# A change to a kernel

A Trainium2 kernel in raw Bass. Each change is traced through the code before it is run; then its result is given, and at the end why.

## The inputs

From the reference program:

~~~python
D_MODEL = 1024
BATCH = 1
SEQ = 512
DEPTH = 2
DEC_BATCH = 8
DEC_SEQ = 1
PAST_LEN = 256
PAGE_SIZE = 128
N_EVEN = (DEPTH + 1) // 2
N_ODD = DEPTH // 2
H_A = 4
DK_A = 64
DV_A = 2 * DK_A
Q_BLOCK = 128
H_B = 4
DK_B = 64
DV_B = 128
MLSTM_CHUNK = 128
GATE_CAP = 15.0
D_RNN = 1280
N_BLK = 5
BW = D_RNN // N_BLK
CONV_W = 4
LRU_C = 8.0
D_FF = -(-8 * D_MODEL // (3 * 256)) * 256
ALPHA = (2.0 * DEPTH) ** 0.25
BETA = (8.0 * DEPTH) ** -0.25
ALIBI_SLOPES = np.array([2.0 ** (-8.0 * (h + 1) / H_A) for h in range(H_A)], np.float32)
EVEN_SIZES = [H_A * 2 * DK_A, H_A * 2 * DK_A, H_A * DV_A, H_B * DK_B, H_B * DK_B, H_B * DV_B, H_B * DV_B, H_B, H_B]
EVEN_SPLITS = np.cumsum(EVEN_SIZES)[:-1].tolist()
P_EVEN = sum(EVEN_SIZES)
D_MIX_EVEN = H_A * DV_A + H_B * DV_B
kernel_name = "hybrid_diffattn_mlstm_rglru_decoder_step"
~~~

The reference program's inputs, by name, type and shape:

~~~text
x_prompt: float32 [1, 512, 1024]
x_sample: float32 [8, 1, 1024]
cache_k: float32 [1, 20, 128, 4, 2, 64]
cache_v: float32 [1, 20, 128, 4, 128]
state_C: float32 [1, 8, 4, 128, 64]
state_n: float32 [1, 8, 4, 64]
state_m: float32 [1, 8, 4]
state_h: float32 [1, 8, 1280]
state_conv: float32 [1, 8, 3, 1280]
page_table: int32 [8, 2]
c_prompt: float32 [1, 1024]
c_sample: float32 [8, 1024]
w_ada: float32 [2, 1024, 6144]
b_ada: float32 [2, 6144]
ln_g: float32 [2, 2, 1024]
ln_b: float32 [2, 2, 1024]
w_in_even: float32 [1, 1024, 3080]
w_out_even: float32 [1, 1024, 1024]
lam: float32 [1, 4, 64]
attn_norm_g: float32 [1, 128]
mlstm_norm_g: float32 [1, 4, 128]
b_i: float32 [1, 4]
b_f: float32 [1, 4]
w_in_odd: float32 [1, 1024, 2560]
w_out_odd: float32 [1, 1280, 1024]
conv_w: float32 [1, 4, 1280]
conv_b: float32 [1, 1280]
w_a: float32 [1, 5, 256, 256]
b_a: float32 [1, 1280]
w_x: float32 [1, 5, 256, 256]
b_x: float32 [1, 1280]
lru_lambda: float32 [1, 1280]
w_ffn_in: float32 [2, 1024, 5632]
w_ffn_out: float32 [2, 2816, 1024]
~~~

## The kernel

This version passes the check below. Parts that the changes do not touch are left out, as marked.

~~~python
from contextlib import ExitStack
import math
import numpy as np
import concourse.bass as bass
from concourse import mybir
F32 = mybir.dt.float32
F32R = mybir.dt.float32r
I32 = mybir.dt.int32
ACT = mybir.ActivationFunctionType
ALU = mybir.AluOpType
AX = mybir.AxisListType
P = 128
D = 1024
KD = D // P
SEQ = 512
NS = 8
HALF = 256
HS = NS // 2
HT = HALF + HS
H = 4
DK = 64
DV = 128
# ... lines 23 to 33 left out
BIG = 1e30
# ... lines 35 to 47 stand in the diff
    c[:, C_ID:C_ID + P] = np.eye(P)
# ... lines 49 to 58 left out
    c[:, C_DROW:C_DROW + 256] = (256 - np.arange(256))[None, :]
# ... lines 60 to 65 stand in the diff
    for b in range(8):
        for h in range(H):
# ... lines 68 to 73 left out
def plan():
    st, use, order = {}, {}, []
    def one(*keys):
        for key in keys:
            use[key] = one.g
            one.g += 1
    one.g = 0
    def stage(name, n, k, m, uses):
        s = Stage(name, n, k, m, uses)
        s.c0, s.g0 = stage.c, one.g
# ... lines 84 to 87 left out
        st[name] = s
# ... lines 89 to 93 left out
    for d in range(FIRST):
        one(("mod", d))
        if d >= 1:
            one(("sel", d - 1))
    one(("sel", FIRST - 1))
    stage("ein", 12, 8, 256, 2)
# ... lines 100 to 108 stand in the diff
        one(("bkv", i))
    one("acol", "gs", ("bc", 0), ("S", 0), ("qb", 0), ("qb", 1))
    for s in range(STEPS):
# ... lines 112 to 121 left out
        if d < NBLK:
            one(("mod", d))
        if s < 15:
# ... lines 125 to 131 stand in the diff
        if s == 6:
# ... lines 133 to 135 left out
        if s == 7:
# ... lines 137 to 146 stand in the diff
    for t in range(8):
        one(("rb", t))
    stage("eout", 4, 8, 256, 2)
    one(("ln", 0, 0), ("ln", 0, 1))
    def ffn(l):
        for hf in range(2):
# ... lines 153 to 157 left out
        st[name] = Stage(name, 5, k, 256, uses)
        st[name].chunks, st[name].groups = [], []
# ... lines 160 to 167 left out
        st[name].c0, st[name].g0 = st[name].chunks[0], st[name].groups[0][0]
# ... lines 169 to 174 left out
def trunk(nc, a, o):
    st, use, order = plan()
# ... lines 177 to 201 left out
    with ExitStack() as ctx:
        def sb(name, shape, dt=F32):
            return ctx.enter_context(nc.sbuf_tensor(name, shape, dt))
        def sem(name):
            return ctx.enter_context(nc.semaphore(name))
# ... lines 207 to 212 left out
        cn = sb("cn", [P, C_END])
# ... lines 214 to 228 left out
        sml = sb("sml", [P, 64])
# ... lines 230 to 234 left out
        ident = cn[:, C_ID:C_ID + P]
# ... lines 236 to 240 left out
        smp = nc.alloc_sbuf_tensor_at("smp", [P, 20, NS], F32, offset=base)
# ... lines 242 to 262 left out
        def am(name, shape, off, dt=F32):
            n = 4
            for x in shape[1:]:
                n *= x
            assert base + O_M + off + n <= 229368, name
            return at(name, shape, O_M + off, dt)
        vtok = am("vtok", [P, 4, 512], 0)
        bkv = am("bkv", [P, 4, 768], 8192)
        ktok = am("ktok", [P, 4, 512], 20480)
# ... lines 272 to 276 left out
        rowc = am("rowc", [P, 2, SEQ], 30720)
# ... lines 278 to 282 left out
        R = am("R", [P, 136], 35968)
# ... lines 284 to 290 left out
        sm8 = am("sm8", [P, 96], 38944)
# ... lines 292 to 294 left out
        cgain = am("cgain", [P, 32], 40096)
        rows = am("rows", [P, 6, 2, HT], 40448)
        cmd = am("cmd", [P, 4, P], 40448)
# ... lines 298 to 303 stand in the diff
        Sb = [at(f"Sb{i}", [P, 2, 512], 8 * HTB + i * 4096) for i in range(2)]
        cm = at("cm", [P, 512], 19 * HTB)
        pvrow = [at(f"pvrow{i}", [P, 512], (5 + i) * HTB) for i in range(2)]
        def slot(name, shape, i, off):
            return nc.alloc_sbuf_tensor_at(name, shape, F32, offset=split_at + 4 * (SLOT * i + off))
        WH0, WH1, WL0, WL1 = 0, 1, NSPLIT, NSPLIT + 1
        sqA = [slot("sqA0", [P, 512], WH0, 0), am("sqA1", [P, 512], 57216)]
        Pq, Sc = slot("Pq", [P, 257], WH0, 512), slot("Sc", [P, NPG, 64], WH0, 776)
        np8, ctmp = slot("np8", [P, 512], WH0, 904), slot("ctmp", [P, 256], WH0, 1416)
# ... lines 313 to 319 stand in the diff
        wbl = at("wbl", [P, 1408], O_L + 7 * HTB + 2048, F32R)
        wr = [[at(f"wr{i}{j}", [P, SLOT], off, F32R) for j, off in enumerate(offs)]
              for i, offs in enumerate(((25088, 33280), (4160, 12480)))]
# ... lines 323 to 346 left out
        freed = [sem(f"psum_freed{i}") for i in range(NGRP)]
# ... lines 348 to 362 left out
        h_ready, hhi_ready, hlo_ready = sem("h_ready"), sem("hhi_ready"), sem("hlo_ready")
# ... lines 364 to 370 stand in the diff
        kw_ready, pb_ready, smax_ready, w_ready = sem("kw_ready"), sem("p_ready"), sem("smax_ready"), sem("w_ready")
# ... lines 372 to 376 left out
        s_out, rss_ready, sq_rows, root_ready, r_ready = sem("sample_out"), sem("rss_ready"), sem("sq_rows"), sem("root_ready"), sem("r_ready")
# ... lines 378 to 387 left out
        def ps(g):
            return psum[g % NGRP]
# ... lines 390 to 413 left out
        def wait_filled(eng, g):
            eng.wait_ge(filled, g + 1)
        def free(ins, g):
            ins.then_inc(freed[g % NGRP], 1)
        def chain(eng, s):
            n = [0]
            def link(ins):
                n[0] += 1
                ins.then_inc(s, 1)
                eng.wait_ge(s, n[0])
            return link
        landed = {}
        def settled(eng, s, n=1):
            landed[s] = landed.get(s, 0) + n
            eng.wait_ge(s, landed[s])
# ... lines 429 to 456 left out
        def raw_free(sp, gc, it=None):
# ... lines 458 to 461 left out
            if is_ada(old):
# ... lines 463 to 466 left out
                else:
                    wait_filled(sp, use[("mod", d)])
# ... lines 469 to 471 left out
        def _(sp):
            def load(s, c, it=None):
                gc = s.chunks[c]
                slot = gc % NRAW
                raw_free(sp, gc, it)
                v = weight_view(s)
                if s.name[:2] == "fi":
                    src = v[bass.ds(c + it * NRAW, 1)].rearrange("a p k g m -> (a p) k g m") if it is not None else v[c]
                    dst = raw[slot][:].rearrange("p (k g m) -> p k g m", k=8, g=2)
                    for g in range(2):
                        sp.dma_start(dst[:, :, g], src[:, :, g]).then_inc(raw_loaded[slot], 16)
                else:
# ... lines 484 to 486 left out
                    sp.dma_start(dst[:, 0:kh], src[:, 0:kh]).then_inc(raw_loaded[slot], 16)
                    sp.dma_start(dst[:, kh:], src[:, kh:]).then_inc(raw_loaded[slot], 16)
            sp.dma_start(cn[:, 0:C_MASK], a["consts"][:, 0:C_MASK]).then_inc(consts_loaded, 16)
            sp.dma_start(xtok[:], a["x_prompt"][0].rearrange("(b p) d -> p b d", p=P)).then_inc(x_loaded, 16)
            for s in order:
# ... lines 492 to 512 left out
                turn = s.c0 > 0 and is_ada(s.c0 - 1) != is_ada(s.c0)
# ... lines 514 to 526 left out
                if s.c0 == 0:
                    sp.dma_start(cn[:, C_MASK:], a["consts"][:, C_MASK:]).then_inc(tables_loaded, 16)
# ... lines 529 to 545 left out
        def _(pool):
# ... lines 547 to 581 left out
            def load_page(i, what, b):
                for g in range(NPG):
                    pg = pool.value_load(pgt[0:1, 2 * b + g:2 * b + g + 1], min_val=0, max_val=NPOOL - 1)
                    src = a[what][0][bass.ds(pg, 1)]
                    src = src.rearrange("a p h j d -> (a p) (h j d)" if what == "cache_k" else "a p h d -> (a p) (h d)")
# ... lines 587 to 592 stand in the diff
            settled(pool, d_cleared)
# ... lines 594 to 601 left out
            for tb in range(4):
                g = use[("kv", tb)]
                pool.wait_ge(freed[g % NGRP], g // NGRP + 1)
                pool.dma_start(o["k_prompt"][0, 0, tb].rearrange("t h j d -> t (h j d)"), ktok[:, tb]).then_inc(kv_stored, 16)
# ... lines 606 to 608 left out
            for h in range(H):
                pool.dma_start(expm[32 * h + 1:32 * h + 8:2], rowc[h:h + 1, 1].rearrange("e (i q) -> e i q", i=4)).then_inc(m_spread, 16)
            pool.wait_ge(stok_ready, 2)
            pool.dma_start(o["k_sample"][0].rearrange("b t h j d -> (b t) (h j d)"), stok[0:NS, 512:1024]).then_inc(tokens_stored, 16)
            pool.dma_start(o["v_sample"][0].rearrange("b t h d -> (b t) (h d)"), stok[0:NS, 1024:1536]).then_inc(tokens_stored, 16)
            def masked_max(h):
# ... lines 615 to 618 left out
                pool.tensor_tensor(cmd[:], cm[:].rearrange("p (i q) -> p i q", i=4),
                                   cn[:, C_MASK:C_MASK + P].unsqueeze(1).broadcast_to([P, 4, P]), ALU.add).then_inc(cmd_ready, 1)
# ... lines 621 to 627 left out
            for s_ in range(STEPS):
# ... lines 629 to 634 left out
                if s_ == 7:
# ... lines 636 to 639 left out
                    pool.dma_start(o["m_sample"][0], sm8[0:NS, 0:4]).then_inc(sample_stored, 16)
                    pool.dma_start(o["n_sample"][0].rearrange("b h k -> b (h k)"), np8[0:NS, 256:512]).then_inc(sample_stored, 16)
                if s_ == 8:
                    pool.wait_ge(cgain_ready, 1)
                    C4 = Cs[:].rearrange("p b (h k) -> p b h k", h=H)
                    for b in range(NS):
                        ins = pool.tensor_tensor(C4[:, b], C4[:, b], cgain[:, 4 * b:4 * b + 4].unsqueeze(2).broadcast_to([P, H, DK]),
# ... lines 647 to 656 stand in the diff
                                   Cs[:].rearrange("p b (h k) -> p (b h) k", h=H)).then_inc(sample_stored, 16)
# ... lines 658 to 663 left out
            pool.wait_ge(tokens_stored, 32)
            pool.wait_ge(sample_stored, 48)
            pool.wait_ge(kv_stored, 64)
# ... lines 667 to 763 left out
        def middle_act(act, link, hi):
            act.wait_ge(tables_loaded, 16)
            act.wait_ge(evac, 24)
# ... lines 767 to 790 stand in the diff
                free(nc.scalar.activation(bkv[:, tb], ps(g)[:].rearrange("p a b -> p (a b)")[:, 0:768], ACT.Identity), g)
# ... lines 792 to 799 left out
            def decay(k):
# ... lines 801 to 808 left out
                nc.scalar.activation(Ex[quarter][:, 0:P], cmd[:, quarter], ACT.Exp, scale=-1.0, bias=bias).then_inc(ex_ready, 1)
# ... lines 810 to 842 left out
            def head_out(h):
# ... lines 844 to 848 left out
                nc.scalar.activation(sqM[:], num, ACT.Square).then_inc(sqm_ready, 1)
# ... lines 850 to 856 stand in the diff
                act.wait_ge(freed[g % NGRP], g // NGRP + 1)
# ... lines 858 to 862 left out
            def past_row(p):
                g = use[("pv8", p)]
                wait_filled(act, g)
                if p >= 2:
# ... lines 867 to 873 stand in the diff
            head_rows(0)
            act.wait_ge(kv_stored, 64)
# ... lines 876 to 878 left out
            for s_ in range(STEPS):
# ... lines 880 to 884 left out
                if s_ == 4:
                    act.wait_ge(dve_q, 5)
                    nc.scalar.activation(sm8[0:NS, 16:24], sm8[0:NS, 16:24], ACT.Exp).then_inc(act_q, 1)
# ... lines 888 to 895 stand in the diff
                    outputs(s_ - 2)
                if s_ == 8:
                    act.wait_ge(dve_q, 6)
                    nc.scalar.activation(Pq[0:64], Pq[0:64], ACT.Exp, bias=t32[0:64, 0, 0:1],
                                         accum_out=t32[0:64, 0, 1:2]).then_inc(act_q, 1)
# ... lines 901 to 907 left out
# ... lines 908 to 913 stand in the diff
                    for hf in range(2):
                        ins = nc.scalar.activation(rsS[:, 4:8, hf * HS:(hf + 1) * HS], proj[:, 16:20, hf, HALF:HT], ACT.Square)
# ... lines 916 to 924 stand in the diff
            settled(act, root_ready)
            act.wait_ge(stored, 16 * count["middle"])
            for t in range(8):
                g = use[("rb", t)]
                act.wait_ge(freed[g % NGRP], g // NGRP + 1)
                nc.scalar.activation(MH[:, t], mxb[t % 2][:], ACT.Identity).then_inc(mix_hi, 1)
                settled(act, mix_hi)
        @block.scalar
        def _(act):
            link = chain(act, act_step)
            def hi(c):
                if c >= n_chunks or is_ada(c):
                    return
                s = chunk_stage[c]
                act.wait_ge(raw_loaded[c % NRAW], 32 * (c // NRAW + 1))
                where = place.get(c)
                if where == "r0":
                    act.wait_ge(mix_lo, 8)
                elif where in ("u0", "bg", "u1"):
                    before = st["oing"] if s.name == "oout" else st["fi" + s.name[2:]]
                    wait_filled(act, chunk_last_use(before.chunks[-1]))
                if in_u(c):
                    for src, high, _ in u_pieces(c, int(where[1])):
                        ins = nc.scalar.activation(high, src, ACT.Identity)
                    ins.then_inc(hi_done, 1)
                    settled(act, hi_done)
                    return
                if where is not None:
                    f = chunk_floats(c)
                    nc.scalar.activation(flat(c)[0][:, 0:f], raw[c % NRAW][:, 0:f], ACT.Identity).then_inc(hi_done, 1)
                    settled(act, hi_done)
                    return
                w = pair_index[c]
                if w >= NSPLIT:
                    wait_filled(act, chunk_last_use(pair_chunks[w - NSPLIT]))
                if s.name == "gate":
                    src = raw[c % NRAW][:, 0:64].rearrange("p (k g m) -> p k g m", k=8, g=2)
                    dst = whi[w % 2][:, 0:1024].rearrange("p (k g m) -> p k g m", k=8, m=32)[:, :, 0:2, 0:4]
                    ins = nc.scalar.activation(dst, src, ACT.Identity)
                else:
                    f = chunk_floats(c)
                    ins = nc.scalar.activation(whi[w % 2][:, 0:f], raw[c % NRAW][:, 0:f], ACT.Identity)
                ins.then_inc(hi_done, 1)
                settled(act, hi_done)
# ... lines 969 to 981 left out
            def split_u0():
                for t in range(KD):
# ... lines 984 to 988 left out
                    nc.scalar.activation(UH[:, t], ub[t % 2][:], ACT.Identity).then_inc(uhi_ready, 1)
# ... lines 990 to 1002 left out
            def ln_mean(r, hf):
                g = use[("ln", r, hf)]
                act.wait_ge(sums_filled, 2 * r + hf + 1)
                nc.scalar.activation(mu[:, hf], ps(g)[:, 0, 0:HT], ACT.Identity).then_inc(mu_ready, 1)
# ... lines 1007 to 1013 left out
            def high_sample(r, hf):
                act.wait_ge(us_ready, 2 * r + hf + 1)
                nc.scalar.activation(UH[:, :, hf, HALF:HT], us[:, hf], ACT.Identity).then_inc(us_hi, 1)
# ... lines 1017 to 1065 left out
            def outputs():
# ... lines 1067 to 1077 left out
                nc.scalar.activation(ysamp[0:NS, 512:1024], ps(g)[0:NS, 1], ACT.Identity).then_inc(y_act, 1)
                settled(act, y_act)
            def ffn(l):
                for hf in range(2):
                    s = st[f"fi{l}{hf}"]
                    for c in range(s.n):
# ... lines 1084 to 1098 left out
                        nc.scalar.activation(HH[:, c], hb[c % 2][:], ACT.Identity).then_inc(hhi_ready, 1)
# ... lines 1100 to 1110 left out
            nc.scalar.activation(sp8[:, 1], sp8[:, 1], ACT.Exp, scale=-1.0).then_inc(act_q, 1)
            settled(act, act_q)
            act.wait_ge(dve_q, 2)
            nc.scalar.activation(lamr[0:1, 258:260], lamr[0:1, 256:258], ACT.Exp).then_inc(act_q, 1)
            settled(act, act_q)
            act.wait_ge(act_q, 2)
            nc.scalar.activation(sp8[:, 1], sp8[:, 1], ACT.Ln, bias=1.0).then_inc(act_q, 1)
# ... lines 1118 to 1132 left out
            def high_xc(t):
                act.wait_ge(cv_ready, t + 1)
                nc.scalar.activation(XH[:, t], xc[:, t], ACT.Identity).then_inc(xch, 1)
# ... lines 1136 to 1171 left out
            def high_y(t):
                act.wait_ge(y_ready, t + 1)
                nc.scalar.activation(YH[:, t], xc[:, t], ACT.Identity).then_inc(yhi_ready, 1)
# ... lines 1175 to 1261 left out
        def middle_dve(dve, link, lo, block_rows, block_select, scale_and_shift, gate_plus_one):
            v = nc.vector
            dve.wait_ge(tables_loaded, 16)
            v.tensor_copy(smp[:, 0:20].rearrange("p t (a b) -> p t a b", a=2), proj[:, 0:20, :, HALF:HT]).then_inc(smp_ready, 1)
            settled(dve, smp_ready)
            v.tensor_scalar(sml[0:4, 8:9], bgi[0:4, 0:1], 1.0 / 15.0, None, ALU.mult).then_inc(dve_q, 1)
# ... lines 1268 to 1272 left out
            link(v.tensor_scalar(rows[0:4, 2], x_f, -1.0, None, ALU.mult))
            v.tensor_tensor(rows[0:4, 2], rows[0:4, 2], x_f, ALU.max).then_inc(dve_q, 1)
# ... lines 1275 to 1289 stand in the diff
                                          ALU.mult, ALU.max))
            link(v.tensor_tensor(rowc[0:4, 1].rearrange("p (a b) -> p a b", a=2), tok(rows[0:4, 3]),
                                 rowc[0:4, 0].rearrange("p (a b) -> p a b", a=2), ALU.add))
            link(v.tensor_copy(rows[0:4, 5, 0, 0:8].rearrange("p (a b) -> p a b", a=2), smpl(rows[0:4, 0])))
            v.tensor_copy(rows[0:4, 5, 0, 8:16].rearrange("p (a b) -> p a b", a=2), smpl(x_f)).then_inc(rows_ready, 1)
            settled(dve, rows_ready)
            for d in range(FIRST, FIRST + EARLY):
# ... lines 1297 to 1302 stand in the diff
                free(v.tensor_copy(stok[0:NS, i * 1024:(i + 1) * 1024], ps(g)[0:NS].rearrange("p a b -> p (a b)")), g)
                dve.wait_ge(freed[g % NGRP], g // NGRP + 1)
                v.memset(sml[:, 10:11], 0.0).then_inc(stok_ready, 1)
# ... lines 1306 to 1349 left out
            def state_keys(h):
# ... lines 1351 to 1353 left out
                v.tensor_tensor(kw[:], bkv[:, :, 512 + h * DK:512 + (h + 1) * DK],
                                wl[:].unsqueeze(2).broadcast_to([P, 4, DK]), ALU.mult).then_inc(kw_ready, 1)
                settled(dve, kw_ready)
            def past_products(b):
# ... lines 1358 to 1361 left out
                v.tensor_tensor(K, K, ps(g)[:, 0:1, :].broadcast_to([P, NPG, 512]), ALU.mult).then_inc(prod_ready, 1)
# ... lines 1363 to 1373 left out
            sel8 = cn[0:NS, C_SEL:C_SEL + 1024].rearrange("p (b m) -> p b m", b=8)
            q_, k_ = stok[0:NS, 1536:1792], stok[0:NS, 1792:2048]
            w8, g8 = sm8[0:NS, 16:20], sm8[0:NS, 20:24]
# ... lines 1377 to 1382 stand in the diff
                    link(v.tensor_reduce(sm8[0:NS, 40 + 4 * i:44 + 4 * i], np8[0:NS, 256:512].rearrange("p (r d) -> p r d", d=DK),
# ... lines 1384 to 1386 left out
                v.scalar_tensor_tensor(Comb[0:64], cn[0:64, C_COMB + 32:C_COMB + 64], neglam[0:64, 0:1],
                                       cn[0:64, C_COMB:C_COMB + 32], ALU.mult, ALU.add).then_inc(comb_ready, 1)
                settled(dve, comb_ready)
            def sample_gates():
# ... lines 1391 to 1394 left out
                v.tensor_tensor(sm8[0:NS, 20:24], sm8[0:NS, 4:8], sm8[0:NS, 0:4], ALU.subtract).then_inc(dve_q, 1)
# ... lines 1396 to 1401 left out
            def pack_states():
                dve.wait_ge(act_q, 9)
# ... lines 1404 to 1413 left out
                v.tensor_tensor(pack[:, 12:16], g8, sm8[0:NS, 56:60], ALU.mult).then_inc(pack_ready, 1)
# ... lines 1415 to 1419 left out
            def spread_pack():
# ... lines 1421 to 1424 left out
                v.tensor_copy(cgain[:].rearrange("p (b h) -> p b h", h=H), pks[:, :, 0:4]).then_inc(cgain_ready, 1)
# ... lines 1426 to 1442 left out
            def state_values():
                g = use["mv"]
                wait_filled(dve, g)
                dve.wait_ge(tokens_stored, 32)
                free(v.tensor_copy(stok[0:NS, 1024:1536], ps(g)[0:NS, 0]), g)
                dve.wait_ge(freed[g % NGRP], g // NGRP + 1)
            def past_probabilities():
                dve.wait_ge(act_q, 10)
# ... lines 1451 to 1461 left out
            def past_out(p):
                g = use[("turn", p)]
                wait_filled(dve, g)
                c0 = HALF + 2 * (p % 2)
                free(v.tensor_tensor(proj[:, 0:4, p // 2, c0:c0 + 2], ps(g)[:, 0, 0:8].rearrange("p (h e) -> p h e", h=H),
                                     t32[:, 0].rearrange("p (h b) -> p h b", h=H)[:, :, 2 * p:2 * p + 2], ALU.add), g)
                dve.wait_ge(freed[g % NGRP], g // NGRP + 1)
# ... lines 1469 to 1477 left out
            def state_sums(p):
# ... lines 1479 to 1489 left out
                v.memset(sml[:, 10:11], 0.0).then_inc(c_new, 1)
                settled(dve, c_new)
            for s_ in range(STEPS):
# ... lines 1493 to 1506 left out
                if s_ == 10:
                    past_weights()
# ... lines 1509 to 1516 stand in the diff
                    weights(s_ - 1)
                if s_ < 16:
                    decayed(s_)
                    if quarter == 3:
# ... lines 1521 to 1527 stand in the diff
                if s_ == 0:
# ... lines 1529 to 1539 left out
                if s_ == 9:
# ... lines 1541 to 1547 stand in the diff
                        if hf == 0:
# ... lines 1549 to 1560 stand in the diff
            link(v.tensor_tensor(x, x, proj[:, 20:24, :, HALF:HT], ALU.mult))
            dve.wait_ge(den_ready, H)
            dve.wait_ge(expm_ready, 1)
            link(v.tensor_tensor(Dn[:], Dn[:], expm[:], ALU.max))
            link(v.scalar_tensor_tensor(Dn[:], Dn[:], EPS, Dn[:], ALU.mult, ALU.mult))
# ... lines 1566 to 1571 stand in the diff
            for hh in range(H):
                rr = slice(32 * hh, 32 * hh + 8)
                ins = v.tensor_scalar(R[rr, P:P + 8], ps(g)[rr, 1, 0:8], EPS, None, ALU.add)
            free(ins, g)
# ... lines 1576 to 1584 stand in the diff
                dve.wait_ge(mix_hi, t + 1)
                v.tensor_tensor(ML[:, t], mxb[t % 2][:], MH[:, t].bitcast(F32), ALU.subtract).then_inc(mix_lo, 1)
                settled(dve, mix_lo)
            for t in range(8):
# ... lines 1589 to 1595 left out
                dve.wait_ge(freed[g % NGRP], g // NGRP + 1)
# ... lines 1597 to 1602 stand in the diff
            v = nc.vector
            def lo(c):
                if c >= n_chunks or is_ada(c):
                    return
                s = chunk_stage[c]
                w = split_index[c]
                dve.wait_ge(hi_done, w + 1)
                if in_u(c):
                    for src, high, low in u_pieces(c, int(place[c][1])):
                        ins = v.tensor_tensor(low, src, high.bitcast(F32), ALU.subtract)
                    ins.then_inc(lo_done, 1)
                    dve.wait_ge(lo_done, w + 1)
                    return
                if s.name == "gate":
                    src = raw[c % NRAW][:, 0:64].rearrange("p (k g m) -> p k g m", k=8, g=2)
                    vh = flat(c)[0][:, 0:1024].rearrange("p (k g m) -> p k g m", k=8, m=32)[:, :, 0:2, 0:4]
                    vl = flat(c)[1][:, 0:1024].rearrange("p (k g m) -> p k g m", k=8, m=32)[:, :, 0:2, 0:4]
                    ins = v.tensor_tensor(vl, src, vh.bitcast(F32), ALU.subtract)
                else:
                    f = chunk_floats(c)
                    wh, wl_ = flat(c)
                    ins = v.tensor_tensor(wl_[:, 0:f], raw[c % NRAW][:, 0:f], wh[:, 0:f].bitcast(F32), ALU.subtract)
                ins.then_inc(lo_done, 1)
                dve.wait_ge(lo_done, w + 1)
# ... lines 1627 to 1652 left out
            def decay_and_lambda():
# ... lines 1654 to 1664 left out
                dve.wait_ge(act_q, 3)
# ... lines 1666 to 1676 left out
            def block_select(d):
                g = use[("sel", d)]
                wait_filled(dve, g)
                l, r0 = d // 12, 4 * (d % 12)
                b = bT[:, l * 48 + r0:l * 48 + r0 + 4].unsqueeze(2).broadcast_to([P, 4, 9])
                free(v.tensor_tensor(modT[l][:, r0:r0 + 4], ps(g)[:, 0, 0:36].rearrange("p (r c) -> p r c", c=9), b, ALU.add), g)
                dve.wait_ge(freed[g % NGRP], g // NGRP + 1)
# ... lines 1684 to 1686 left out
            def gate_plus_one(l, j):
                gt = part(2 * l + j, 2)
                link(v.tensor_scalar(gt, gt, 1.0, None, ALU.add))
            def scale_and_shift(q):
                r = q - 1
                link(v.tensor_scalar(G9[:, q], part(q, 1), 1.0, None, ALU.add))
                if r < 0:
                    link(v.tensor_copy(B9[:, q], part(q, 0)))
                else:
                    lb = lnT[:, :, 4 + r:5 + r].broadcast_to([P, KD, 9])
                    lg = lnT[:, :, r:r + 1].broadcast_to([P, KD, 9])
                    link(v.tensor_tensor(B9[:, q], G9[:, q], lb, ALU.mult))
                    link(v.tensor_tensor(B9[:, q], B9[:, q], part(q, 0), ALU.add))
                    link(v.tensor_tensor(G9[:, q], G9[:, q], lg, ALU.mult))
# ... lines 1701 to 1769 left out
            def ln_rstd(r, hf):
                dve.wait_ge(sd_ready, 2 * r + hf + 1)
                v.reciprocal(rstd[:, hf], tv[:, hf]).then_inc(rstd_ready, 1)
# ... lines 1773 to 1869 left out
            for c in range(s.n):
                for m in range(2):
                    t, g = 2 * c + m, s.g0 + 2 * c + m
                    wait_filled(dve, g)
                    scale = 0.125 if t < 4 or 12 <= t < 14 else 1.0
# ... lines 1875 to 1877 left out
                v.memset(sml[:, 5:6], 0.0).then_inc(evac, 2)
# ... lines 1879 to 1989 left out
            for i, key in enumerate(("osA", "osB")):
# ... lines 1991 to 1997 left out
                v.memset(sml[:, 7:8], 0.0).then_inc(out_ready, 1)
# ... lines 1999 to 2016 left out
        def middle_pe(pe, begin, done, block_products, block_turn):
# ... lines 2018 to 2021 left out
# ... lines 2022 to 2036 stand in the diff
# ... lines 2037 to 2057 left out
            T.transpose(ps(g)[0:NS, 0, 0:4], rows[0:4, 5, 0, 0:8], ident[0:4, 0:4])
            done(T.transpose(ps(g)[0:NS, 0, 4:8], rows[0:4, 5, 0, 8:16], ident[0:4, 0:4]))
# ... lines 2060 to 2066 stand in the diff
                begin(g)
# ... lines 2068 to 2116 left out
            def pv(u):
# ... lines 2118 to 2122 left out
                for kb in range(i + 1):
                    ins = T.matmul(ps(g)[:, 0, 0:P], vtok[:, kb, h * DV:(h + 1) * DV], wTb[u % 2][:, kb * P:(kb + 1) * P],
                                   start=(kb == 0), stop=(kb == i))
                done(ins)
# ... lines 2127 to 2142 stand in the diff
                g = use["st"]
# ... lines 2144 to 2162 left out
            def past_values(p):
                g = use[("pv8", p)]
                begin(g)
                pe.wait_ge(wts_ready, 1)
                for e in range(2):
                    pe.wait_ge(past_loaded[e], 32 * (4 + p + 1))
                    for pg in range(NPG):
                        j = 32 * (2 * e + pg)
                        ins = T.matmul(ps(g)[j:j + 32, 0], wTs[:, pg], page[e][:, pg], start=True, stop=True)
                done(ins)
            def past_turn(p):
                g = use[("turn", p)]
                begin(g)
                gv = use[("pv8", p)]
                pe.wait_ge(freed[gv % NGRP], gv // NGRP + 1)
                for h in range(H):
                    ins = T.matmul(ps(g)[:, 0, 2 * h:2 * h + 2], pvrow[p % 2][:, h * DV:(h + 1) * DV],
                                   cn[:, C_PV + 8 * p + 2 * h:C_PV + 8 * p + 2 * h + 2], start=True, stop=True)
                done(ins)
            def outer(p):
                g = use[("oc", p)]
                begin(g)
# ... lines 2185 to 2191 stand in the diff
                begin(g)
# ... lines 2193 to 2212 left out
            for s_ in range(STEPS):
# ... lines 2214 to 2223 left out
                if d < NBLK:
                    block_products(d)
                if s_ < 15:
# ... lines 2227 to 2233 stand in the diff
                if s_ == 6:
# ... lines 2235 to 2239 left out
                    state_values()
# ... lines 2241 to 2250 stand in the diff
            pe.wait_ge(r_ready, 1)
            for t in range(8):
# ... lines 2253 to 2266 stand in the diff
            T = nc.tensor
# ... lines 2268 to 2270 left out
            def done(ins, n=1):
                ins.then_inc(filled, n)
# ... lines 2273 to 2420 left out
            def block_products(d):
                g = use[("mod", d)]
                begin(g)
                s = st["ada0" if d < FIRST else "adaB"]
                for e in range(2):
                    gc = s.c0 + 2 * (d - (0 if d < FIRST else FIRST)) + e
                    pe.wait_ge(raw_loaded[gc % NRAW], 32 * (gc // NRAW + 1))
                    for k in range(4):
                        for j in range(4):
                            w0 = k * 512 + j * P
                            ins = T.matmul(ps(g)[32 * j:32 * j + 32, 0, 0:P], cF[:, 4 * e + k], raw[gc % NRAW][:, w0:w0 + P],
                                           start=(e == 0 and k == 0), stop=(e == 1 and k == 3))
                    if e == 0:
                        ins.then_inc(half_done, 1)
                done(ins)
# ... lines 2436 to 2488 left out
            def turn(hf, k0, k1, first=False):
# ... lines 2490 to 2523 left out
    arrays, ins = {}, {}
# ... lines 2525 to 2527 left out
        ins[name] = nc.dram_tensor(f"in_{name}", arr.shape, mybir.dt.from_np(arr.dtype), kind="ExternalInput").ap()
# ... lines 2529 to 2532 left out
~~~

## The check

Each version is built for the chip and then run in the instruction-level simulator with its race detector on. The run must end, and the outputs must be finite and agree with the reference within bounds. A version can fail by a data race, a semaphore race, a deadlock, NaN or inf, wrong values, a read of memory that it has not written, or a refusal by the build. The simulator fills memory that was never written with NaN and refuses most reads of bytes that still belong to an earlier tile.

## Change 1, to the kernel above

~~~diff
--- before.py
+++ after.py
@@ -35,13 +35,14 @@
 EPS = 1e-5
 NRAW, NSPLIT, NGRP = 4, 2, 4
 SLOT = 2048
-STEPS, NBLK, FIRST, EARLY = 18, 24, 4, 4
+STEPS, NBLK, FIRST, EARLY = 18, 24, 4, 3
+PAST_AT, TURN_AT = {10: 0, 12: 1, 13: 2, 15: 3}, {11: 0, 13: 1, 14: 2, 16: 3}
 MIX = [("oinx", 0), ("oinx", 1), ("oinx", 2), ("wax", 0), ("oinx", 3), ("wax", 1), ("oinx", 4), ("wax", 2), ("oing", 0),
        ("oing", 1), ("wax", 3), ("wax", 4), ("oing", 2), ("oing", 3), ("oing", 4)]
 NEARLY = 6
 C_ID, C_ADA, C_MASK, C_DIST, C_SEL, C_COMB, C_SLOPE, C_DROW = 0, 128, 168, 296, 808, 1832, 1896, 1897
-C_SELV, C_ONE, C_PV = 2154, 2218, 2282
-C_END = 2314
+C_SELV, C_ONE, C_PV, C_HEAD = 2154, 2218, 2282, 2314
+C_END = 2318
 def constants():
     c = np.zeros((P, C_END), np.float32)
     i = np.arange(P)
@@ -60,6 +61,8 @@
     for r in range(9):
         for j in range(4):
             c[32 * j + r, C_ADA + 9 * j + r] = 1.0
+    for h in range(H):
+        c[32 * h:32 * h + 32, C_HEAD + h] = 1.0
     for t in range(8):
         c[:, C_SELV + 8 * t + t] = 1.0 / DV
         c[:, C_ONE + 8 * t + t] = 1.0
@@ -100,9 +103,11 @@
     stage("gate", 1, 8, 128, 1)
     one("lam")
     stage("adaB", 2 * (NBLK - FIRST), 4, 512, 0)
-    for i in range(EARLY):
-        one(("kv", i), ("mod", FIRST + i))
-        if i >= 1:
+    for i in range(4):
+        one(("kv", i))
+        if i < EARLY:
+            one(("mod", FIRST + i))
+        if 1 <= i <= EARLY:
             one(("sel", FIRST + i - 1))
     one("stokA", "stokB")
     for i in range(4):
@@ -125,7 +130,7 @@
             one(("S", s + 1))
         if 1 <= s < 17:
             one(("T", s - 1))
-        if d <= NBLK:
+        if s >= 1 and d <= NBLK:
             one(("sel", d - 1))
         if s < 6:
             one(("qb", s + 2))
@@ -137,10 +142,10 @@
             one("st", "mv")
         if s == 9:
             one("wT", ("oc", 0))
-        if 11 <= s <= 14:
-            one(("turn", s - 11))
-        if 10 <= s <= 13:
-            one(("pv8", s - 10))
+        if s in TURN_AT:
+            one(("turn", TURN_AT[s]))
+        if s in PAST_AT:
+            one(("pv8", PAST_AT[s]))
         if s == 12:
             one(("oc", 1))
     one(("rms", 3))
@@ -298,6 +303,7 @@
         sqM = am("sqM", [P, 512], 42496)
         Wb = [am(f"Wb{i}", [P, 512], 44960 + i * 2048) for i in range(2)]
         wTb = [am(f"wTb{i}", [P, 512], 49056 + i * 2048) for i in range(2)]
+        R4 = am("R4", [P, H, 136], 44960)
         CN = am("CN", [P, H, P], 53152)
         st8 = [am(f"st8{i}", [P, 8], 55200 + i * 32) for i in range(2)]
         modrow = am("modrow", [P, 2, P], 56192)
@@ -313,7 +319,7 @@
         Cs = slot("Cs", [P, NS, 256], WH1, 0)
         page = [slot(f"page{i}", [P, NPG, 512], WL0, i * 1024) for i in range(2)]
         stok = slot("stok", [P, 2048], WL1, 0)
-        outer_k = [slot(f"outer_k{i}", [P, 512], WL1, i * 512) for i in range(2)]
+        outer_k = [stok[:, i * 512:(i + 1) * 512] for i in range(2)]
         MH, ML = at("MH", [P, 8, 2, HT], O_U, F32R), at("ML", [P, 8, 2, HT], O_U + 8 * HTB, F32R)
         mxb = [at(f"mxb{i}", [P, 2, HT], (8 + i) * HTB) for i in range(2)]
         wbh = nc.alloc_sbuf_tensor_at("wbh", [P, 1408], F32R, offset=CN0 + C_MASK * 4)
@@ -364,7 +370,7 @@
         evac = sem("proj_evacuated")
         act_q, dve_q = sem("act_answer"), sem("dve_ask")
         lam_ready, smp_ready, rows_ready, stok_ready = sem("lam_ready"), sem("smp_ready"), sem("rows_ready"), sem("stok_ready")
-        kv_stored, tokens_stored, sample_stored = sem("kv_stored"), sem("tokens_stored"), sem("sample_stored")
+        kv_stored, zeroed, tokens_stored, sample_stored = sem("kv_stored"), sem("zeroed"), sem("tokens_stored"), sem("sample_stored")
         past_loaded = [sem(f"past_loaded{i}") for i in range(2)]
         state_loaded, state_n_loaded, m_spread, d_cleared = (sem(n) for n in ("state_loaded", "state_n_loaded", "m_spread", "d_cleared"))
         cmd_ready, ex_ready, wl_ready = sem("cmd_ready"), sem("ex_ready"), sem("wl_ready")
@@ -587,6 +593,8 @@
                     pool.dma_start(page[i][:, g], src).then_inc(past_loaded[i], 16)
             pool.memset(R[:], 1.0).then_inc(d_cleared, 1)
             settled(pool, d_cleared)
+            pool.memset(sm8[:], 0.0).then_inc(d_cleared, 1)
+            settled(pool, d_cleared)
             pool.memset(Dn[:], 0.0).then_inc(d_cleared, 1)
             settled(pool, d_cleared)
             pool.memset(expm[:], 0.0).then_inc(d_cleared, 1)
@@ -647,10 +655,11 @@
                                                  ALU.mult)
                     ins.then_inc(c_scaled, 1)
                     settled(pool, c_scaled)
-                if 11 <= s_ <= 13:
-                    wait_filled(pool, use[("pv8", s_ - 11)])
+                if s_ in (11, 13, 14):
+                    p = TURN_AT[s_]
+                    wait_filled(pool, use[("pv8", p)])
                     for e in range(2):
-                        load_page(e, "cache_v", 2 * (s_ - 10) + e)
+                        load_page(e, "cache_v", 2 * (p + 1) + e)
                 if s_ == 14:
                     pool.wait_ge(c_new, 2)
                     pool.dma_start(o["C_sample"][0].rearrange("b h v k -> v (b h) k"),
@@ -767,24 +776,33 @@
             nc.scalar.activation(proj[:, 20:24], proj[:, 20:24], ACT.Sigmoid).then_inc(act_q, 1)
             settled(act, act_q)
             act.wait_ge(act_q, 4)
+            def token_rows(tb):
+                g = use[("kv", tb)]
+                wait_filled(act, g)
+                link(nc.scalar.activation(ktok[:, tb], ps(g)[:, 0], ACT.Identity))
+                free(nc.scalar.activation(vtok[:, tb], ps(g)[:, 1], ACT.Identity), g)
+                act.wait_ge(freed[g % NGRP], g // NGRP + 1)
             g = use_gate
             wait_filled(act, g)
             act.wait_ge(dve_q, 3)
             nc.scalar.activation(rows[0:4, 0], ps(g)[0:4, :, 0:HT], ACT.Tanh, scale=1.0 / 15.0,
                                  bias=sml[0:4, 8:9]).then_inc(act_q, 1)
             settled(act, act_q)
+            zeros = cn[:, C_DIST:C_DIST + 512]
+            nc.scalar.activation(rowc[:, 0], zeros, ACT.Copy, scale=0.0).then_inc(zeroed, 1)
+            settled(act, zeroed)
+            token_rows(0)
             act.wait_ge(dve_q, 4)
             nc.scalar.activation(rows[0:4, 2], rows[0:4, 2], ACT.Exp, scale=-1.0).then_inc(act_q, 1)
             settled(act, act_q)
             act.wait_ge(act_q, 6)
             nc.scalar.activation(rows[0:4, 2], rows[0:4, 2], ACT.Ln, bias=1.0).then_inc(act_q, 1)
             settled(act, act_q)
-            for tb in range(4):
-                g = use[("kv", tb)]
-                wait_filled(act, g)
-                link(nc.scalar.activation(ktok[:, tb], ps(g)[:, 0], ACT.Identity))
-                free(nc.scalar.activation(vtok[:, tb], ps(g)[:, 1], ACT.Identity), g)
-                act.wait_ge(freed[g % NGRP], g // NGRP + 1)
+            nc.scalar.activation(stok[:, 0:1536].rearrange("p (a b) -> p a b", a=3), zeros.unsqueeze(1).broadcast_to([P, 3, 512]),
+                                 ACT.Copy, scale=0.0).then_inc(zeroed, 1)
+            settled(act, zeroed)
+            for tb in range(1, 4):
+                token_rows(tb)
             for tb in range(4):
                 g = use[("bkv", tb)]
                 wait_filled(act, g)
@@ -850,7 +868,7 @@
                 settled(act, sqm_ready)
                 nc.scalar.activation(tok(proj[:, 16 + h]), num.rearrange("p (a b) -> p a b", a=2), ACT.Identity).then_inc(num_ready, 1)
                 settled(act, num_ready)
-                act.wait_ge(d_cleared, 2)
+                act.wait_ge(d_cleared, 3)
                 nc.scalar.activation(Dn[32 * h:32 * h + 8], ps(g)[32 * h:32 * h + 8, 1, 0:P], ACT.Abs).then_inc(den_ready, 1)
                 settled(act, den_ready)
                 free(nc.scalar.activation(CN[:, h], ps(g)[:, 1, P:2 * P], ACT.Identity), g)
@@ -867,7 +885,7 @@
                     wait_filled(act, use[("turn", p - 2)])
                 free(nc.scalar.activation(pvrow[p % 2][:], ps(g)[:, 0], ACT.Identity), g)
                 act.wait_ge(freed[g % NGRP], g // NGRP + 1)
-            act.wait_ge(d_cleared, 3)
+            act.wait_ge(d_cleared, 4)
             act.wait_ge(m_spread, 64)
             nc.scalar.activation(expm[:], expm[:], ACT.Exp, scale=-1.0).then_inc(expm_ready, 1)
             settled(act, expm_ready)
@@ -888,8 +906,8 @@
                     settled(act, act_q)
                     nc.scalar.activation(sm8[0:NS, 24:28], sm8[0:NS, 0:4], ACT.Exp, scale=-1.0).then_inc(act_q, 1)
                     settled(act, act_q)
-                if 11 <= s_ <= 14:
-                    past_row(s_ - 11)
+                if s_ in TURN_AT:
+                    past_row(TURN_AT[s_])
                 if s_ in (7, 11, 15):
                     square_rows((s_ - 7) // 4)
                 if s_ >= 2:
@@ -908,6 +926,10 @@
                 if s_ < 16 and quarter == 0:
                     state_weights(h)
                 if s_ == 16:
+                    act.wait_ge(tokens_stored, 32)
+                    act.wait_ge(sample_stored, 48)
+                    hi(st["eout"].c0)
+                if s_ == 17:
                     act.wait_ge(s_out, 1)
                     for hf in range(2):
                         nc.scalar.activation(rsS[:, 0:4, hf * HS:(hf + 1) * HS], proj[:, 0:4, hf, HALF:HT], ACT.Square)
@@ -916,9 +938,6 @@
                     ins.then_inc(rss_ready, 1)
                     settled(act, rss_ready)
                     link(nc.scalar.activation(sml[:, 12:13], epsc[:], ACT.Sqrt))
-                    act.wait_ge(tokens_stored, 32)
-                    act.wait_ge(sample_stored, 48)
-                    hi(st["eout"].c0)
             hi(st["eout"].c0 + 1)
             act.wait_ge(sq_rows, 1)
             nc.scalar.activation(R[:], R[:], ACT.Sqrt).then_inc(root_ready, 1)
@@ -1275,15 +1294,18 @@
             settled(dve, dve_q)
             dve.wait_ge(dve_q, 4)
             link(v.tensor_scalar(x_f, x_f, 0.0, None, ALU.min))
+            dve.wait_ge(act_q, 5)
+            free(v.tensor_copy(sml[0:1, 11:12], ps(g)[0:1, 0, 0:1]), g)
+            dve.wait_ge(freed[g % NGRP], g // NGRP + 1)
+            link(v.tensor_scalar(rows[0:4, 0], rows[0:4, 0], 15.0, None, ALU.mult))
             dve.wait_ge(act_q, 7)
-            free(v.tensor_scalar(rows[0:4, 0], rows[0:4, 0], 15.0, None, ALU.mult), g)
-            dve.wait_ge(freed[g % NGRP], g // NGRP + 1)
             link(v.tensor_tensor(x_f, x_f, rows[0:4, 2], ALU.subtract))
             one_row = ones[0:4, 0:1].broadcast_to([4, HALF])
             for hf in range(2):
                 ini = 0.0 if hf == 0 else rows[0:4, 3, 0, HALF - 1:HALF]
                 link(v.tensor_tensor_scan(rows[0:4, 3, hf, 0:HALF], one_row, x_f[:, hf, 0:HALF], ini, ALU.mult, ALU.add))
             link(v.tensor_tensor(tok(rows[0:4, 4]), tok(rows[0:4, 0]), tok(rows[0:4, 3]), ALU.subtract))
+            dve.wait_ge(zeroed, 1)
             for hf in range(2):
                 ini = 0.0 if hf == 0 else rowc[0:4, 0, HALF - 1:HALF]
                 link(v.tensor_tensor_scan(rowc[0:4, 0, hf * HALF:(hf + 1) * HALF], one_row, rows[0:4, 4, hf, 0:HALF], ini,
@@ -1297,6 +1319,8 @@
                 block_rows(d)
                 if d > FIRST:
                     block_select(d - 1)
+            block_select(FIRST + EARLY - 1)
+            dve.wait_ge(zeroed, 2)
             for i, key in enumerate(("stokA", "stokB")):
                 g = use[key]
                 wait_filled(dve, g)
@@ -1377,6 +1401,7 @@
             bv = smp[:, 16:20].rearrange("p h b -> p b h")
             bc = lambda x: x.unsqueeze(2).broadcast_to([NS, H, DK])
             def own_scores():
+                dve.wait_ge(d_cleared, 4)
                 for i in range(2):
                     link(v.tensor_tensor(np8[0:NS, 256:512], stok[0:NS, 256 * i:256 * (i + 1)], stok[0:NS, 512 + 256 * i:768 + 256 * i],
                                          ALU.mult))
@@ -1509,8 +1534,8 @@
                     state_sums(0)
                 if s_ == 13:
                     state_sums(1)
-                if 12 <= s_ <= 15:
-                    past_out(s_ - 12)
+                if s_ - 1 in TURN_AT:
+                    past_out(TURN_AT[s_ - 1])
                 if s_ < 16:
                     maxima(s_)
                 if 1 <= s_ < 17:
@@ -1521,7 +1546,7 @@
                         state_keys(h)
                 if d < NBLK:
                     block_rows(d)
-                if d <= NBLK:
+                if s_ >= 1 and d <= NBLK:
                     block_select(d - 1)
                 if s_ <= 6:
                     past_sums(s_ + 1)
@@ -1541,7 +1566,11 @@
                     past_probabilities()
                 if s_ == 10:
                     outer_keys(1)
-                if s_ == 15:
+                if s_ == 9:
+                    gate_plus_one(0, 0)
+                    scale_and_shift(1)
+                    gate_plus_one(0, 1)
+                if s_ == 17:
                     hv = hS[:].rearrange("p (b h) -> p b h", h=H)
                     for hf in range(2):
                         ins = v.tensor_copy(proj[:, 16:20, hf, HALF:HT], hv[:, hf * HS:(hf + 1) * HS].rearrange("p b h -> p h b"))
@@ -1549,12 +1578,6 @@
                             link(ins)
                     ins.then_inc(s_out, 1)
                     settled(dve, s_out)
-            gate_plus_one(0, 0)
-            scale_and_shift(1)
-            gate_plus_one(0, 1)
-            for j in range(2):
-                scale_and_shift(2 + j)
-                gate_plus_one(1, j)
             lo(st["eout"].c0)
             dve.wait_ge(rss_ready, 1)
             x = proj[:, 16:20, :, HALF:HT]
@@ -1566,6 +1589,7 @@
             g = use[("rms", 2)]
             dve.wait_ge(freed[g % NGRP], g // NGRP + 1)
             link(v.tensor_tensor(R[0:96, 0:P], R[0:96, 0:P], Dn[0:96], ALU.add))
+            lo(st["eout"].c0 + 1)
             g = use[("rms", 3)]
             wait_filled(dve, g)
             v.tensor_tensor(R[96:104, 0:P], ps(g)[96:104, 0, 0:P], Dn[96:104], ALU.add)
@@ -1576,9 +1600,10 @@
             dve.wait_ge(freed[g % NGRP], g // NGRP + 1)
             v.memset(sml[:, 10:11], 0.0).then_inc(sq_rows, 1)
             settled(dve, sq_rows)
-            lo(st["eout"].c0 + 1)
             dve.wait_ge(root_ready, 1)
-            v.reciprocal(R[:], R[:]).then_inc(r_ready, 1)
+            link(v.reciprocal(R[:], R[:]))
+            v.tensor_tensor(R4[:], R[:].unsqueeze(1).broadcast_to([P, H, 136]),
+                            cn[:, C_HEAD:C_HEAD + H].unsqueeze(2).broadcast_to([P, H, 136]), ALU.mult).then_inc(r_ready, 1)
             settled(dve, r_ready)
             dve.wait_ge(gated, H)
             def low_mixed(t):
@@ -1597,6 +1622,9 @@
                 if t >= 1:
                     low_mixed(t - 1)
             low_mixed(7)
+            for j in range(2):
+                scale_and_shift(2 + j)
+                gate_plus_one(1, j)
         @block.vector
         def _(dve):
             link = chain(dve, dve_step)
@@ -2022,15 +2050,16 @@
             begin(use["lam"])
             pe.wait_ge(lam_ready, 1)
             done(T.matmul(ps(use["lam"])[:, 0, 0:1], ones[0:1, :], neglr[0:1], start=True, stop=True))
-            pe.wait_ge(evac, 24)
+            pe.wait_ge(evac, 12)
             for tb in range(4):
                 g = use[("kv", tb)]
                 begin(g)
                 for i in range(8):
                     ins = T.transpose(ps(g)[:, i // 4, (i % 4) * P:(i % 4 + 1) * P], blk(4 + i, tb), ident)
                 done(ins)
-                block_products(FIRST + tb)
-                if tb >= 1:
+                if tb < EARLY:
+                    block_products(FIRST + tb)
+                if 1 <= tb <= EARLY:
                     block_turn(FIRST + tb - 1)
             pe.wait_ge(smp_ready, 1)
             for key, first in (("stokA", 0), ("stokB", 8)):
@@ -2060,7 +2089,7 @@
             def head_rows(h):
                 g = use[("bc", h)]
                 begin(g)
-                done(T.matmul(ps(g)[:, 0], cn[0:4, C_SEL + h * P:C_SEL + (h + 1) * P], rowc[0:4, 0], start=True, stop=True))
+                done(T.matmul(ps(g)[:, 0], cn[:, C_SEL + h * P:C_SEL + (h + 1) * P], rowc[:, 0], start=True, stop=True))
             def head_scores(h, s_):
                 p0 = 64 * (h % 2)
                 g = use[("mS", h, s_)]
@@ -2127,16 +2156,16 @@
             def query_rows(b):
                 g = use[("qb", b)]
                 begin(g)
-                pe.wait_ge(stok_ready, 2)
-                sel = cn[0:NS, C_SEL + b * P:C_SEL + (b + 1) * P]
-                T.matmul(ps(g)[:, 0], sel, stok[0:NS, 0:512], start=True, stop=True)
-                done(T.matmul(ps(g)[:, 1, 0:256], sel, stok[0:NS, 1536:1792], start=True, stop=True))
+                for i, t in enumerate((0, 1, 2, 3, 12, 13)):
+                    ins = T.matmul(ps(g)[:, i // 4, (i % 4) * P:(i % 4 + 1) * P], smp[:, t, b:b + 1].broadcast_to([P, P]), ident,
+                                   start=True, stop=True)
+                done(ins)
             def spread_pack():
                 g = use["pk"]
                 begin(g)
                 pe.wait_ge(pack_ready, 1)
                 for b in range(NS):
-                    ins = T.matmul(ps(g)[:, 0, 16 * b:16 * b + 16], cn[0:NS, C_SEL + b * P:C_SEL + (b + 1) * P], sm8[0:NS, 64:80],
+                    ins = T.matmul(ps(g)[:, 0, 16 * b:16 * b + 16], cn[:, C_SEL + b * P:C_SEL + (b + 1) * P], sm8[:, 64:80],
                                    start=True, stop=True)
                 done(ins)
             def past_scores():
@@ -2185,7 +2214,7 @@
                 pe.wait_ge(outer_ready, p + 1)
                 for e in range(2):
                     h = 2 * p + e
-                    ins = T.matmul(ps(g)[:, e], stok[0:NS, 1024 + h * DV:1024 + (h + 1) * DV], outer_k[e][0:NS], start=True, stop=True)
+                    ins = T.matmul(ps(g)[:, e], stok[:, 1024 + h * DV:1024 + (h + 1) * DV], outer_k[e][:], start=True, stop=True)
                 done(ins)
             def square_sums(h):
                 g = use[("rms", h)]
@@ -2227,7 +2256,7 @@
                     scores(s_ + 1)
                 if 1 <= s_ < 17:
                     transposes(s_ - 1)
-                if d <= NBLK:
+                if s_ >= 1 and d <= NBLK:
                     block_turn(d - 1)
                 if s_ < 6:
                     query_rows(s_ + 2)
@@ -2241,10 +2270,10 @@
                 if s_ == 9:
                     past_weights()
                     outer(0)
-                if 11 <= s_ <= 14:
-                    past_turn(s_ - 11)
-                if 10 <= s_ <= 13:
-                    past_values(s_ - 10)
+                if s_ in TURN_AT:
+                    past_turn(TURN_AT[s_])
+                if s_ in PAST_AT:
+                    past_values(PAST_AT[s_])
                 if s_ == 12:
                     outer(1)
             square_sums(3)
@@ -2253,14 +2282,13 @@
                 g = use[("rb", t)]
                 begin(g)
                 h, j = t % 4, t // 4
-                rr = slice(32 * h, 32 * h + 8)
                 for i in range(4):
                     b = 2 * i + j
-                    T.matmul(ps(g)[:, i // 2, (i % 2) * P:(i % 2 + 1) * P], cn[rr, C_SEL + b * P:C_SEL + (b + 1) * P], R[rr, 0:P],
+                    T.matmul(ps(g)[:, i // 2, (i % 2) * P:(i % 2 + 1) * P], cn[:, C_SEL + b * P:C_SEL + (b + 1) * P], R4[:, h, 0:P],
                              start=True, stop=True)
                 for hf in range(2):
-                    ins = T.matmul(ps(g)[:, hf, HALF:HT], cn[rr, C_SEL + j * P:C_SEL + (j + 1) * P],
-                                   R[rr, P + hf * HS:P + (hf + 1) * HS], start=True, stop=True)
+                    ins = T.matmul(ps(g)[:, hf, HALF:HT], cn[:, C_SEL + j * P:C_SEL + (j + 1) * P],
+                                   R4[:, h, P + hf * HS:P + (hf + 1) * HS], start=True, stop=True)
                 done(ins)
         @block.tensor
         def _(pe):
~~~

### Trace

1. Hunks in order.
- EARLY 4→3; PAST_AT, TURN_AT tables; C_HEAD, C_END +4.
- C_HEAD mask: 1.0 on rows 32h..32h+31.
- plan: kv for 4 blocks, mod for i<3, sel for 1≤i≤3; loop sel from s≥1; turn/pv8 steps remapped.
- R4 at 44960; outer_k becomes stok views; semaphore `zeroed`.
- Pool: memset sm8 (d_cleared +1); page reloads at s 11, 13, 14.
- ACT: zeroes rowc[:,0] and stok[:,0:1536]; token_rows(0) moved up; d_cleared waits 3, 4; past_row remapped; hi(eout c0) at s 16, squares at s 17.
- DVE: gate group freed by a dummy PSUM read; waits on zeroed, d_cleared; block_select(6) added; past_out remapped; gate/scale calls moved; s_out at s 17; lo(c0+1) earlier; R4 product.
- PE: evac 24→12; block products and turns as planned; head_rows, spread_pack, outer and rb widened to 128 rows; query_rows reads smp.

2. Group order. Plan: kv0 mod4, kv1 mod5 sel4, kv2 mod6 sel5, kv3 sel6. The PE loop gives the same sequence: products for tb<3, turns for tb 1..3. DVE runs d=4,5,6: rows4, rows5, sel4, rows6, sel5, then the added `block_select(6)`. The definition of d is left out. If it is FIRST+EARLY+s, s=0 gives d=7, and sel6 is skipped on plan, PE and DVE alike by `s >= 1`. d=24 falls at s=17, inside STEPS=18, so sel23 is kept. In both plan and PE, turn precedes pv8 within a step. The three orders agree.

3. d_cleared counts: R=1, sm8=2, Dn=3, expm=4. head_out needs Dn and waits 3. The expm Exp waits 4. own_scores waits 4, which covers sm8. Each memset is followed by `settled`, so every value has one source. The passing waits 2 and 3 shift by exactly one.

4. `zeroed`. ACT increments to 1 after rowc[:,0] and to 2 after stok, settling each. DVE waits 1 before the scan into `rowc[0:4, 0]` and 2 before the stok copies. Can ACT fail to reach 2? It needs dve_q 4, which DVE raises before its new waits, and kv0 filled, which needs evac 12 and lam. Neither depends on DVE passing `zeroed`. The source `cn[:, C_DIST:...]` is covered by `act.wait_ge(tables_loaded, 16)` and is finite, so scale 0 writes 0.

5. Does zeroing stok collide with the weight slot? stok is `slot(..., WL1, 0)`, the low half read by PE. ACT has passed evac 24, so all 12 ein chunks are consumed. It has also passed `wait_filled(act, g)` on the gate group, so the gate chunk is consumed too. adaB chunks skip hi and lo through `is_ada`. No later reader of WL1 exists before eout. rowc at 30720 lies in the `am` region, and what used that region earlier is left out.

6. Gate group free. ACT's Tanh reads ps(g) and raises act_q to 5: the printed wait 4 precedes it, and the later waits 6 and 7 match Exp and Ln. DVE waits 5, then reads `ps(g)[0:1,0,0:1]`, so this read and the Tanh are never on that bank together. The ×15 on rows[0:4,0] follows the Tanh write through the same wait. ACT's Exp and Ln touch rows[...,2] only. A copy from PSUM to SBUF is legal on DVE.

7. evac 12. The kv transposes read blk(4..11), that is tiles t=4..11. evac rises by 2 per chunk, after `t = 2c, 2c+1`. The value 12 means c=0..5, tiles 0..11, which is exactly enough. The increment sits on a trailing memset, and the settling lines before it are left out. The removed wait 24 is replaced for later PE work by `pe.wait_ge(smp_ready, 1)`, which DVE raises after its whole ein loop. PE also runs all ein matmuls earlier in its own program order.

8. Widened matmuls: is every row written? head_rows reads rowc[:,0], zeroed in step 4. spread_pack reads sm8[:,64:80], set by the memset; PE's pack_ready wait follows own_scores's d_cleared wait on DVE. outer reads stok[:,1024:1536] and outer_k = stok[:,0:1024], all inside the zeroed 0:1536. Rows 8..127 stay zero provided outer_keys writes [0:NS] only; that body is left out. outer_k occupies the same bytes as before (WL1, offsets 0 and 512) and now carries stok's name, so the zeroed rows are read under the name that wrote them. With zero moving rows, the values of C_SEL beyond row 8 do not matter.

9. query_rows. smp[:,t,b] broadcast as [128,128] against ident gives out[m,n]=smp[n,t,b]. Old: stok columns 0:512 are tiles 0..3. stokB starts at tile 8 in column 1024, so 1536:1792 is tiles 12 and 13. New i=0..3 go to bank 0 and i=4,5 to bank 1 columns 0:256, the same layout. Each matmul is start and stop, and the Trainium skill, PSUM — Partial Sum Buffer, states that such a start clears bits and not data. smp_ready is waited earlier on PE. A zero column step on the stationary operand is fp32, so the fast-load step limit does not apply; whether the builder takes step 0 there, the Trainium skill does not say.

10. Past pipeline. pv8 p runs at s=10,12,13,15 and turn p at 11,13,14,16. Pool waits for pv8 0 at 11, pv8 1 at 13 and pv8 2 at 14, and loads b=2,3 / 4,5 / 6,7. These are the same sequences, and past_loaded reaches 32·(4+p+1). ACT past_row p runs at the turn step and waits turn p−2 before reusing pvrow. past_out runs at 12,14,15,17. At 17 it precedes the `s_ == 17` block, so s_out follows DVE's last write to proj[:,0:4]. With NGRP=4, a reused bank is freed by engine work at its own step or the next; the left-out groups prevent a full count.

11. hi(eout c0) at s 16 writes a whi slot, WH0 (sqA0, Pq, np8) or WH1 (Cs). It was at s 16 before too, but behind the s_out wait. np8 is covered by sample_stored 48. The count of three stores (m, n, C) gives 48, so Cs is also covered. square_rows(2) runs at s 15, and sqA[0] is read by PE's square_sums; the ordering lines are left out. Index 2 maps to sqA[0] if taken mod 2, so removing the s_out wait is the open place. At s 16 the old s_out came from DVE step 15. Whether that implied PE's read of rms 2 cannot be seen.

12. R4: 4·136·4 = 2176 bytes, 44960..47136, over Wb[0] and the start of Wb[1]. Wb is last read by the transposes at s≤16, whose groups DVE or ACT consumed before root_ready. DVE writes all of R4 before `r_ready`. The rb matmul sums C_SEL[k]·R4[k,h]; only rows 32h..32h+31 are nonzero. R was set to 1.0, so its other rows stay finite after Sqrt and reciprocal; `R[0:96] + Dn` keeps them finite too. The result matches if C_SEL is zero on rows 32h+8..32h+31; those constants are left out.

13. Moved gate calls. At s=9, d=16, so layer 0 blocks 0..11 are selected. Layer 1 calls run after low_mixed(7), after sel23. lo(c0+1) waits on hi_done from ACT's hi(c0+1), which comes before ACT's `sq_rows` wait, so there is no cycle. It overwrites a WL slot, page or stok, last read by pv8 3 and outer 1, both consumed earlier on DVE.

14. Weighing. No printed line yields a certain fault. The counts, group orders and zero fills line up. The possible faults rank as follows: a race of the earlier hi against sqA0, a build refusal of the step-0 stationary operand, then C_SEL rows. The riskiest new access is the 128-row read of stok in outer. It is closed by the ACT zero fill and `dve.wait_ge(zeroed, 2)`. The forecast is a pass.

Verdict before the run: it passes the check (chance of passing: 62 in 100).

### Result

The version passed the check. It also gave the right result on a Trainium2 chip.

## Why change 1 passed

A near version read memory that it had not written, or went out of bounds:

~~~text
RuntimeError: Attempt to read data for sbuf tensor outer_k0_124 (id: 113) accessed memory that's potentially conflicting with
  - stok_123 (line 314, 
~~~

From that version to this one:

~~~diff
--- before.py
+++ after.py
@@ -320,5 +320,5 @@
         page = [slot(f"page{i}", [P, NPG, 512], WL0, i * 1024) for i in range(2)]
         stok = slot("stok", [P, 2048], WL1, 0)
-        outer_k = [slot(f"outer_k{i}", [P, 512], WL1, i * 512) for i in range(2)]
+        outer_k = [stok[:, i * 512:(i + 1) * 512] for i in range(2)]
         MH, ML = at("MH", [P, 8, 2, HT], O_U, F32R), at("ML", [P, 8, 2, HT], O_U + 8 * HTB, F32R)
         mxb = [at(f"mxb{i}", [P, 2, HT], (8 + i) * HTB) for i in range(2)]
~~~

The weak place was `outer`, whose matmul went from `outer_k[e][0:NS]` to `outer_k[e][:]`, a read of all 128 partitions.

The deciding rule comes from the check and the message, not from the Trainium skill: the simulator refuses most reads of bytes that still belong to another tensor.

The new ACT fill writes zeros as `stok[:, 0:1536]`. In the near version, `slot(f"outer_k{i}", [P, 512], WL1, i * 512)` made `outer_k0` a separate tensor over stok's columns 0:512. Partitions 8..127 were then likely written only as `stok`, since `outer_keys` is left out and probably writes `[0:NS]`. The message names that pair: a read of `outer_k0_124` conflicting with `stok_123`. It does not print the instruction; the matmul in `outer` is the likely reader.

The line that keeps it right is `outer_k = [stok[:, i * 512:(i + 1) * 512] for i in range(2)]`. Columns 0:1024 lie inside the fill and carry the name that wrote them. `dve.wait_ge(zeroed, 2)` and `pe.wait_ge(outer_ready, p + 1)` order the fill before the read.

The earlier passing kernel had the same `slot` line; its `[0:NS]` read kept it off those partitions. The near version addresses the same bytes, so a chip would likely read zeros there: not run.

The trace in hindsight. A detail was false: step 13 says that pv8 3 and outer 1 were both consumed on DVE, but `past_row` on ACT reads and frees the pv8 groups. DVE follows pv8 3 through `past_out(3)`, which waits for turn 3, so the step's conclusion stands. Step 8 decided it, noting that `outer_k` now carries stok's name over zeroed columns; step 14 named the stok read and the fill but dropped that naming point.

The result settles three doubts for these inputs: step 9's zero-step stationary operand built and gave right values on the chip, step 12's C_SEL rows gave matching values, and step 11's possible race of `hi` with `sqA0` was not reported by the detector.

Left-out lines or guesses carried steps 2 (`d`), 5 (earlier use of rowc's bytes), 7 (settling), 8 (`outer_keys`, order of `own_scores`), 10 (groups), 11 (sqA index), 12 (constants, Wb readers) and 13 (slot of `lo`).

To carry over. When a matmul operand is widened from a few partitions to all 128 over a zero fill, check that the added partitions were written under the same tensor name that the matmul reads. An alias allocated separately at the same offset does not count as written in the simulator, while a view of the filled tensor does.
